# A change to a kernel

A Trainium2 kernel in raw Bass. Each change is traced through the code before it is run; then its result is given, and at the end why.

## The inputs

From the reference program:

~~~python
D_MODEL = 1024
BATCH = 1
SEQ = 256
DEPTH = 2
MEM_LEN = 256
HEAD_DIM = 64
DIFF_HEADS = 4
DIFF_QK = 32
DIFF_V = 2 * DIFF_QK
MLA_HEADS = 4
MLA_Q_RANK = 256
MLA_KV_RANK = 128
MLA_NOPE = 64
MLA_ROPE = 32
MLA_V = 64
SWA_Q_HEADS = 8
SWA_KV_HEADS = 2
SWA_GROUP = SWA_Q_HEADS // SWA_KV_HEADS
SWA_WINDOW = 128
D_MIX = DIFF_HEADS * DIFF_V + MLA_HEADS * MLA_V + SWA_Q_HEADS * HEAD_DIM
IN_SIZES = [DIFF_HEADS * 2 * DIFF_QK, DIFF_HEADS * 2 * DIFF_QK, DIFF_HEADS * DIFF_V,
            MLA_Q_RANK, MLA_KV_RANK, MLA_ROPE,
            SWA_Q_HEADS * HEAD_DIM, SWA_KV_HEADS * HEAD_DIM, SWA_KV_HEADS * HEAD_DIM]
D_IN = sum(IN_SIZES)
IN_SPLITS = [int(v) for v in np.cumsum(IN_SIZES)[:-1]]
X_HEADS = 4
X_HEAD_DIM = D_MODEL // X_HEADS
D_FF = -(-8 * D_MODEL // (3 * 256)) * 256
N_ALIBI = DIFF_HEADS + SWA_Q_HEADS
QBLK = 128
ROPE_THETA = 10000.0
EPS = 1e-6
CTX_LEN = 256
GRID_W = 64
N_HEADS = 16
HEAD_DIM_2 = D_MODEL // N_HEADS
D_FF_2 = 2816
N_MIXERS = 2
def setup_inputs(seed=0):
    out = dict(first_inputs(seed))
    for name, value in second_inputs(seed + 1).items():
        if name != "x":
            out[name + "_2"] = value
    return out
def setup_inputs(seed=0):
    import zlib
    import numpy as np
    out = dict(_drawn_inputs(seed))
    spreads = {}
    factors = {'g_mix_post': 2.783,
     'diff_head_g': 3.191,
     'mla_q_norm_g': 8.0,
     'mla_kv_norm_g': 8.0,
     'g_x_pre': 3.321,
     'g_x_post': 3.268,
     'g_ffn_pre': 3.0,
     'g_ffn_post': 4.174,
     'ctx_2': 200.0,
     'ada_b_2': 3.881,
     'na_rpb_2': 64.0,
     'c_ctx_2': 8.0}
    for name, (base, spread) in spreads.items():
        noise = np.random.default_rng([zlib.crc32(name.encode()), seed]).standard_normal(out[name].shape)
        drawn = base * np.exp(spread * noise) if base else spread * noise
        out[name] = jnp.asarray(drawn.astype(out[name].dtype))
    for name, factor in factors.items():
        out[name] = (out[name] * factor).astype(out[name].dtype)
    return out
~~~

## The kernel

This version passes the check below. Parts that the changes do not touch are left out, as marked.

~~~python
import math
from contextlib import ExitStack, contextmanager
import numpy as np
import concourse.bass as bass
from concourse import mybir
ALU = mybir.AluOpType
ACT = mybir.ActivationFunctionType
F32 = mybir.dt.float32
F32R = mybir.dt.float32r
I32 = mybir.dt.int32
AX = mybir.AxisListType.X
P = 128
D = 1024
SEQ = 256
T = SEQ // P
KC = D // P
# ... lines 17 to 23 stand in the diff
D_IN = 1952
IN_GW = D_IN // 4
EPS = 1e-6
AQ, AK, AV, CQ, CKV, KR, WQ, WK, WV = 0, 256, 512, 768, 1024, 1152, 1184, 1696, 1824
DIFF_H, DIFF_D, DIFF_V = 4, 32, 64
MLA_H, NOPE, ROPE, MLA_V = 4, 64, 32, 64
MLA_D = NOPE + ROPE
SWA_H, SWA_D = 8, 64
X_H, X_D = 4, 256
NA_H, NA_D, GRID = 16, 64, 64
# ... lines 34 to 56 left out
HALF_FIRST = 3
# ... lines 58 to 94 left out
class Known:
    def __init__(self, eng, sems):
        self.eng, self.sems = eng, sems
# ... lines 98 to 100 left out
    def at(self, s, value):
        assert value > 0, (s, value)
        if self.turn is None:
            return value
        assert s in self.steps, s
        return self.turn * self.steps[s] + value
# ... lines 107 to 109 left out
    def up(self, s, k=1):
        self.n[s] += k
        self.newest = s
        return self.sems[s], k
# ... lines 114 to 116 left out
    def turns(self, times, **steps):
        before = dict(self.n)
        self.steps, self.newest = steps, None
        with self.eng.Fori(0, times) as i:
            self.turn = i
            yield i
        self.turn = None
        for s, v in self.n.items():
            got = v - before[s]
            assert got == 0 or got == steps.get(s, 0), (s, got, steps.get(s))
            self.n[s] = before[s] + times * got
def spread(ap, n, at=1):
    dims = [tuple(x) for x in ap.ap]
    return bass.AP(ap.tensor, ap.offset, dims[:at] + [(0, n)] + dims[at:])
def build(nc, ins, out):
    ctx = ExitStack()
# ... lines 133 to 141 stand in the diff
        h_hi = sb("h_hi", [P, KC, SEQ], F32R)
        h_lo = sb("h_lo", [P, KC, SEQ], F32R)
        rows = sb("rows", [P, 3, D])
        keysT = sb("keysT", [P, KC, SEQ])
        vals = sb("vals", [P, T, D])
        ident = sb("ident", [P, P])
        cols = sb("cols", [P, N_COLS])
# ... lines 149 to 203 left out
            ("band", [P, T, SEQ], F32), ("csig", [P, KC, 2], F32), ("lam_t", [P, 4, DIFF_D], F32))
        ps = ctx.enter_context(nc.psum_tensor("ps", [P, 8, 512], F32))
        ada_m = nc.dram_tensor("ada_m", (DEPTH, 2, 9 * D), F32, kind="Internal").ap()
        rpb_w = nc.dram_tensor("rpb_w", (NA_H, GRID, 7, GRID), F32, kind="Internal").ap()
# ... lines 208 to 214 stand in the diff
            "taken",
            "turned",
            "affine",
            "affine_s",
            "split_hi",
            "split_lo",
# ... lines 221 to 267 left out
        sems = {s: ctx.enter_context(nc.semaphore(s)) for s in sem_names}
# ... lines 269 to 279 left out
        def mixer_maps():
# ... lines 281 to 289 left out
            for h in range(MLA_H):
                maps.append(dict(
# ... lines 292 to 294 left out
                    both=None if h % 2 else o[:, :, 256 + h * MLA_V:256 + (h + 2) * MLA_V]))
            for h in range(SWA_H):
                kv, p0 = h // 4, (h % 2) * 64
                maps.append(dict(
# ... lines 299 to 302 left out
                    both=None if h % 2 else o[:, :, 512 + h * SWA_D:512 + (h + 2) * SWA_D]))
# ... lines 304 to 309 left out
        def na_maps():
            maps = []
            for pair, t, c in ((pair, t, c) for pair in range(NA_H // 2) for t in range(T) for c in range(2)):
                h, p0 = 2 * pair + c, c * NA_D
                maps.append(dict(
# ... lines 315 to 320 left out
                    both=None if c else qkv[:, t:t + 1, h * NA_D:(h + 2) * NA_D]))
# ... lines 322 to 401 left out
        def ada_vectors(g):
            return 2 if g < ADA_BOTH else 1
# ... lines 404 to 419 left out
        def _(sp):
            my = Known(sp, sems)
            group = [0]
            stored = [0]
            asked = []
# ... lines 425 to 427 left out
                made[0] += 1
            def start():
                for dst, src in ((x[:, :, :], ins["x"][0].rearrange("(t p) d -> p t d", p=P)),
# ... lines 431 to 464 stand in the diff
                extra = extra or {}
                def unit(at):
                    u = my.n["units"]
# ... lines 468 to 482 stand in the diff
                        extra[done]()
# ... lines 484 to 504 stand in the diff
                stream("na_w_qkv" if w == "na_w_kv" else w, first, 4 * groups)
            def kv_weights(w):
                stream(w, 0, KV_UNITS)
                n_kv[0] = my.n["units"]
            def products_y(w, keys=False, ada_load=False, sums=False, done=0):
# ... lines 510 to 512 left out
                extra = ada_extra([3 if keys else 0])
                if keys:
                    extra[3] = lambda had=extra[3], u=n_kv[0]: (sp.wait_ge(sems["w_used"], my.at("w_used", u)), had())
                stream(w, 0, 8, extra, rolled=False)
            def ffn_in(w, rms=False, ada=False):
                if not ada:
                    stream(w, 0, 4 * FG)
                    return
                stream(w, 0, 4, rolled=False)
                src, u0, g0 = ins[w], my.n["units"], group[0]
# ... lines 523 to 543 stand in the diff
            def ada_rows(part):
                if part == 0:
                    for j in range(7):
                        src = bass.AP(ins["na_rpb_2"].tensor, (4 + j) * RPB_W + 15,
                                      [(RPB_H * RPB_W, NA_H), (-1, GRID), (1, GRID)])
                        sp.dma_start(rpb_w[:, :, j, :], src).then_inc(sems["rpb_out"], 16)
                sp.wait_ge(sems["ada_stored"], 16 * ADA_GROUPS * (part + 1))
                for s, (layer, who) in (((0, (0, 0)), (1, (0, 1))), ((2, (1, 0)),))[part]:
                    sp.dma_start(mrow[:, s, :],
                                        ada_m[layer, who].rearrange("(v p) -> v p", p=P)).then_inc(*my.up("mrow_in", 16))
# ... lines 554 to 558 left out
            def load_tables():
                ada_store()
                sp.wait_ge(sems["ada_steps"], my.at("ada_steps", my.n["ada_steps"] + KC * ada_vectors(ADA_GROUPS * DEPTH - 1)))
                sp.wait_ge(sems["rpb_out"], 16 * 7)
                sp.dma_start(mask_n[:, :, :], ins["na_mask"]).then_inc(sems["na_in"], 16)
                sp.dma_start(ada_land[:, 1, T * SEQ:T * SEQ + 128], ins["na_rope"]).then_inc(sems["na_in"], 16)
# ... lines 565 to 571 stand in the diff
                def biases():
                    for h in range(NA_BIAS, NA_H):
# ... lines 574 to 580 stand in the diff
                sp.wait_ge(sems["x_new"], my.next("x_new", T * made[0]))
                sp.dma_start(out[0].rearrange("(t p) d -> p t d", p=P), x[:, :, :]).then_inc(*my.up("out_stored", 16))
                sp.wait_ge(sems["out_stored"], my.at("out_stored", 16))
            forward({
                "start": start, "products": products, "products_in": lambda l: stream(f"w_in{l}", 0, 16), "kv_weights": kv_weights,
# ... lines 586 to 590 left out
        def _(pool):
            my = Known(pool, sems)
            pool.memset(land[:, :, :], 0.0).then_inc(*my.up("zeroed"))
            def lo():
# ... lines 595 to 597 left out
                pool.wait_ge(sems["hi_ready"], my.next("hi_ready"))
                for half in (slice(0, UW // 2), slice(UW // 2, UW)):
                    done = pool.tensor_tensor(w_lo[:, slot, half], land[:, slot, half], w_hi[:, slot, half].bitcast(F32), ALU.subtract)
                done.then_inc(*my.up("lo_ready"))
            seen = [0]
            def los(until):
                count = min(until, UNITS) - my.n["units"]
                if count >= 2 * RING:
                    with my.turns(count // RING, units=RING, hi_ready=RING, lo_ready=RING):
                        for _ in range(RING):
                            lo()
                    count %= RING
                for _ in range(count):
                    lo()
# ... lines 612 to 630 left out
                    ins_ = pool.tensor_tensor(heads[t], heads[t], spread(ghead[:, l, :], DIFF_H), ALU.mult)
                ins_.then_inc(*my.up("o_done"))
            def mask(h):
                slot = f"bias_in{h % NA_BIAS}"
# ... lines 635 to 641 stand in the diff
                units(4 * NA_GROUPS)
            def attend(which, l):
                if which == "mixer":
# ... lines 645 to 651 stand in the diff
                "products": lambda w, groups, width, dst, **kw: units(4 * groups), "products_y": lambda w, **kw: units(8),
                "products_in": lambda l: units(16), "kv_weights": lambda w: units(KV_UNITS), "products_q": lambda w: units(8),
                "products_na": products_na, "attend": attend, "ffn_in": lambda w, **kw: units(4 * FG),
                "ffn_out": lambda w, **kw: units(FC),
            })
            los(UNITS)
        @block.scalar
        def _(act):
# ... lines 660 to 665 left out
            def split(count):
                def unit():
                    u = n["units"]
                    n["units"] += 1
                    slot = u % RING
                    act.wait_ge(sems[f"landed{slot}"], my.at(f"landed{slot}", 16 * (u // RING + 1)))
                    if u - RING + 1 > 0:
                        act.wait_ge(sems["w_used"], my.at("w_used", u - RING + 1))
                    act.activation(w_hi[:, slot, :], land[:, slot, :], ACT.Copy).then_inc(*my.up("hi_ready"))
                count = min(count, UNITS - n["units"])
                while count and (my.turn is not None or n["units"] < RING or count < 2 * RING):
                    unit()
                    count -= 1
                if count >= 2 * RING:
                    with my.turns(count // RING, units=RING, w_used=RING, hi_ready=RING,
                                  **{f"landed{s}": 16 for s in range(RING)}):
                        for _ in range(RING):
                            unit()
                    count %= RING
                for _ in range(count):
                    unit()
# ... lines 687 to 711 left out
            def products(w, groups, width, dst, then=None):
# ... lines 713 to 726 left out
                split(3)
                n["w_used"] += 4 * groups
                act.wait_ge(sems["w_used"], my.at("w_used", n["w_used"]))
                high(2)
# ... lines 731 to 737 stand in the diff
                    act.wait_ge(sems["ada_steps"], ada_steps_of(10 * l))
                for kp in range(KC // 2):
                    act.wait_ge(sems["turned"], my.next("turned"))
                    for c in range(2):
                        k = 2 * kp + c
                        gain = G_MEM + 8 * l + k
# ... lines 744 to 750 stand in the diff
                for t in range(T):
                    act.activation(z[:, 0, 384 * t:384 * t + 256], zin[:, t, CQ:CQ + 256], ACT.Square,
# ... lines 753 to 759 stand in the diff
                        copy_pair(dst[:, 2 * kp:2 * kp + 2, :], kp, scale)
                for dst, units, scale in ((keysT, (2, 1, 5), 1.0), (qT_n, (1, 2, 5), NA_D ** -0.5), (kT_n, (1, 2, 1), 1.0)):
                    split(units[0])
                    copies(dst, (0, 1), scale)
                    split(units[1])
                    copies(dst, (2, 3), scale)
                    split(units[2])
# ... lines 767 to 787 left out
            def ffn_in(w, rms=False, ada=False):
                if rms:
                    act.wait_ge(sems["rstd"], my.at("rstd", n["rstd"]))
                def silu(g):
                    act.wait_ge(sems["w_used"], my.next("w_used", 4))
                    act.wait_ge(sems["taken"], my.at("taken", n["taken"]))
                    n["taken"] += 1
                    for t in range(T):
                        done = act.activation(sg[:, t, :], group_out(g, t, 0, 256), ACT.Silu,
                                              scale=stat[:, R_X + t:R_X + t + 1] if rms else 1.0)
                    done.then_inc(*my.up("silu_ready"))
                def split_hid(g, at):
# ... lines 800 to 813 stand in the diff
                want = n["made"] - (T - 1 - t)
                if n["x_new"] < want:
                    act.wait_ge(sems["x_new"], my.next("x_new", want - n["x_new"]))
            def load_rows(what):
                residual()
                for slot, (name, *at) in enumerate(what):
                    if name == "ada":
                        layer, who, v = at
                        want = 16 * ADA_GROUPS * (layer + 1)
                        if n["ada_stored"] < want:
                            act.wait_ge(sems["ada_stored"], my.next("ada_stored", want - n["ada_stored"]))
# ... lines 825 to 829 left out
            def mla_weights(l):
                act.dma_start(wq_up[:, :, :], ins["mla_w_q_up"][l].rearrange("(k p) n -> p k n", p=P)).then_inc(*my.up("mla_w_in", 16))
                act.dma_start(wkv_up[:, :], ins["mla_w_kv_up"][l]).then_inc(*my.up("mla_w_in", 16))
            def load_io(name):
                act.dma_start(io[:, :, :], ins[name][0].rearrange("(t p) d -> p t d", p=P)).then_inc(sems["io_in"], 16)
# ... lines 835 to 843 left out
            def halves(src, gain=None, mod=None, folded=None):
# ... lines 845 to 859 left out
                def high(i):
# ... lines 861 to 866 left out
                    act.activation(half_of(h_hi, i), turned_bank(i), ACT.Copy).then_inc(*my.up("split_hi"))
                return affine, high
            def make_h(src, gain=None, mod=None, folded=None):
                affine, high = halves(src, gain, mod, folded)
                for i in range(4):
                    if gain is None and i % 2:
                        affine(i)
                    high(i)
# ... lines 875 to 881 stand in the diff
                n["made"] += T
            def square_y(t, half):
                act.activation(rows[:, 1 + t, half * GW:(half + 1) * GW], bank(2 * t + half), ACT.Square,
                               accum_out=stat[:, R_SQ[t] + half:R_SQ[t] + half + 1]).then_inc(*my.up("squares"))
            def rms(units, early=False, gain=None):
                n["made"] += T
                n["w_used"] += units
                if early:
                    act.wait_ge(sems["w_used"], my.at("w_used", n["w_used"] - 4))
# ... lines 891 to 898 left out
                act.wait_ge(sems["w_used"], my.at("w_used", n["w_used"]))
# ... lines 900 to 943 left out
            def turn_o(name):
                for kp in range(KC // 2):
                    act.wait_ge(sems["turned"], my.next("turned"))
                    act.activation(flat(h_hi[:, 2 * kp:2 * kp + 2, :]), bank(TURN + kp), ACT.Copy).then_inc(*my.up("split_hi"))
                n["split_lo"] += KC // 2
            def o_hi(kp):
                act.wait_ge(sems["turned"], my.next("turned"))
                act.activation(flat(h_hi[:, 2 * kp:2 * kp + 2, :]), bank(TURN_O_BANK[kp]), ACT.Copy).then_inc(*my.up("split_hi"))
            def copy_pair(dst, kp, scale=1.0):
                act.wait_ge(sems["turned"], my.next("turned"))
# ... lines 954 to 957 left out
            def mixer_prep(l):
                for c in range(3):
                    gain = G_MQ + 2 * l + c if c < 2 else G_MKV + l
                    act.wait_ge(sems["turned"], my.next("turned"))
# ... lines 962 to 969 left out
                for kp in range(4):
                    dst = (q96T, k96T)[kp // 2]
                    act.wait_ge(sems["turned"], my.next("turned"))
# ... lines 973 to 1034 left out
            def conv():
                a0 = n["affine"]
                for kp in range(KC // 2 + 1):
                    if kp < KC // 2:
                        act.wait_ge(sems["turned"], my.next("turned"))
# ... lines 1040 to 1044 left out
                    if kp:
                        act.wait_ge(sems["affine"], my.next("affine"))
                        k = kp - 1
                        act.activation(flat(h_hi[:, 2 * k:2 * k + 2, :]), flat(aff[:, k % 2, :, :]), ACT.Copy).then_inc(*my.up("split_hi"))
# ... lines 1049 to 1058 left out
        def _(dve):
            my = Known(dve, sems)
            n = my.n
            ada_at = [0]
# ... lines 1063 to 1156 left out
                    dve.wait_ge(sems["split_hi"], my.next("split_hi"))
# ... lines 1158 to 1175 left out
                dve.wait_ge(sems["split_hi"], my.next("split_hi"))
# ... lines 1177 to 1190 left out
                    dve.wait_ge(sems["w_used"], my.next("w_used", 4))
# ... lines 1192 to 1195 left out
                dve.wait_ge(sems["w_used"], my.next("w_used", 4))
# ... lines 1197 to 1214 left out
                    dve.wait_ge(sems["split_hi"], my.next("split_hi"))
# ... lines 1216 to 1225 left out
                dve.wait_ge(sems["w_used"], my.at("w_used", n["w_used"] + 4))
# ... lines 1227 to 1259 left out
            def ffn_in(w, rms=False, ada=False):
# ... lines 1261 to 1263 left out
                    dve.wait_ge(sems["silu_ready"], my.next("silu_ready"))
# ... lines 1265 to 1274 left out
                times = (FG - 1) // 2
                both = ada_vectors(ada_at[0])
                sums = dict(ada_steps=KC * both, ada_mm=1, ada_sum=1, ada_bias_in=16 * both, ada_stored=16,
# ... lines 1278 to 1344 left out
                    dve.wait_ge(sems["w_used"], my.at("w_used", n["w_used"] + units - 4))
# ... lines 1346 to 1354 left out
                dve.wait_ge(sems["w_used"], my.next("w_used", units))
# ... lines 1356 to 1450 left out
                        dve.tensor_tensor(one["both"].rearrange("p t (c d) -> p c t d", c=2), got, spread(inv, d, 3),
                                          ALU.mult).then_inc(*my.up("o_taken", 2))
# ... lines 1453 to 1482 left out
                dve.wait_ge(sems["split_hi"], my.next("split_hi"))
                dve.tensor_tensor(h_lo[:, 2 * kp:2 * kp + 2, :], bank(TURN_O_BANK[kp]).rearrange("p (a b) -> p a b", a=2),
                                         h_hi[:, 2 * kp:2 * kp + 2, :].bitcast(F32), ALU.subtract).then_inc(*my.up("split_lo"))
            def products_na():
                dve.wait_ge(sems["na_in"], my.next("na_in", 32))
                dve.wait_ge(*my.last())
                for g in range(4):
                    dve.wait_ge(sems["w_used"], my.next("w_used", 4))
                    rope_out(g % 2, product_columns("qkv", g, GW))
                product_out(4)
            def product_out(g):
                dve.wait_ge(sems["w_used"], my.next("w_used", 4))
# ... lines 1495 to 1520 left out
            def conv():
# ... lines 1522 to 1540 left out
                for kp in range(KC // 2 + 1):
                    if kp < KC // 2:
                        convolve(kp)
                    if kp:
                        k = kp - 1
                        dve.wait_ge(sems["split_hi"], my.next("split_hi"))
                        dve.tensor_tensor(h_lo[:, 2 * k:2 * k + 2, :], aff[:, k % 2, :, :],
                                                 h_hi[:, 2 * k:2 * k + 2, :].bitcast(F32), ALU.subtract).then_inc(*my.up("split_lo"))
            def ada_sums():
                g = ada_at[0]
                both = ada_vectors(g)
                for k in range(KC):
                    if k % 2 == 0:
                        dve.wait_ge(sems[f"ada_in{k // 2}"], my.next(f"ada_in{k // 2}", 16))
                    if k == KC - 1 and g > 0:
                        dve.wait_ge(sems["ada_mm"], my.at("ada_mm", n["ada_mm"]))
                    w = ada_land[:, k // 2, (k % 2) * GW:(k % 2 + 1) * GW]
                    for who in range(both):
# ... lines 1559 to 1563 left out
                        else:
                            dve.wait_ge(sems["ada_steps"], my.at("ada_steps", n["ada_steps"] - both + 1))
                            ins_ = dve.scalar_tensor_tensor(to, w, c, acc, ALU.mult, ALU.add)
                        ins_.then_inc(*my.up("ada_steps"))
            def ada_rows_out():
                g = ada_at[0]
                ada_at[0] += 1
                dve.wait_ge(sems["ada_mm"], my.next("ada_mm"))
                dve.wait_ge(sems["ada_bias_in"], my.next("ada_bias_in", 16 * ada_vectors(g)))
                if g > 0:
                    dve.wait_ge(sems["ada_stored"], my.next("ada_stored", 16))
                dve.tensor_tensor(ada_o[:, :], ps[0:2, ADA_OUT, :], ada_b[:, :], ALU.add).then_inc(*my.up("ada_sum"))
# ... lines 1576 to 1599 left out
        def _(pe):
# ... lines 1601 to 1603 left out
            ada_at = [0]
# ... lines 1605 to 1628 left out
            def group(banks, width, new=False, after=None):
                for j in range(4):
                    if new:
                        pe.wait_ge(sems["split_lo"], my.at("split_lo", n["split_lo"] - 3 + j))
                    u = n["units"]
                    n["units"] += 1
                    pe.wait_ge(sems["lo_ready"], my.at("lo_ready", u + 1))
                    for a in range(2):
                        k = 2 * j + a
                        done = product(u, a, k, h_hi, h_lo, [[(bank(b, width), 0)] for b in banks], width, k == 0, k == KC - 1)
                    done.then_inc(*my.up("w_used"))
                    if after and j in after:
                        after[j]()
            def group_by_tile(banks, width, fresh=False, after=None):
                u = n["units"]
                n["units"] += 4
                for t in range(T):
# ... lines 1646 to 1648 left out
                    for j in range(4):
                        if t == 0:
                            pe.wait_ge(sems["lo_ready"], my.at("lo_ready", u + j + 1))
                        if fresh and j % 2 == 0:
                            pe.wait_ge(sems["split_lo"], my.at("split_lo", n["split_lo"] - 3 + 2 * t + j // 2))
# ... lines 1654 to 1658 left out
                        if t:
                            done.then_inc(*my.up("w_used"))
# ... lines 1661 to 1664 left out
            def kv_unit(i):
# ... lines 1666 to 1670 left out
                pe.wait_ge(sems["lo_ready"], my.at("lo_ready", u + 1))
# ... lines 1672 to 1674 left out
                done.then_inc(*my.up("w_used"))
            def row_unit(j):
                u = n["units"]
                n["units"] += 1
                pe.wait_ge(sems["lo_ready"], my.at("lo_ready", u + 1))
# ... lines 1680 to 1682 left out
                done.then_inc(*my.up("w_used"))
            def out_unit(j):
                pe.wait_ge(sems["split_lo"], my.at("split_lo", n["split_lo"] + max(j + 1, 2)))
# ... lines 1686 to 1691 left out
                        pe.wait_ge(sems["taken"], my.at("taken", n["taken"] - 1))
# ... lines 1693 to 1702 left out
                pe.wait_ge(sems["taken"], my.at("taken", n["taken"] - 1))
# ... lines 1704 to 1723 left out
                        pe.wait_ge(sems["taken"], my.at("taken", n["taken"]))
# ... lines 1725 to 1729 left out
                    pe.wait_ge(sems["taken"], my.at("taken", n["taken"] - 1))
                    group((g % 2, g % 2 + 2), GW, after=turned_in(g))
                    n["taken"] += 1
            def products(w, groups, width, dst, then=None):
# ... lines 1734 to 1736 left out
                if then:
                    for g in range(2, groups):
                        pe.wait_ge(sems["taken"], my.at("taken", n["taken"] - 1))
                        if g == groups - 1:
                            make_h(**then, now=True)
                            group_by_tile((1, 3), width)
                        else:
                            group((g % 2, g % 2 + 2), width)
# ... lines 1745 to 1755 stand in the diff
                if not done:
                    group((0, 2), GW, True)
                else:
# ... lines 1759 to 1772 left out
            def turn_hid(g):
                pe.wait_ge(sems["taken"], my.at("taken", n["taken"]))
                pe.wait_ge(sems["split_lo"], my.at("split_lo", n["split_lo"]))
                for c in range(2):
                    for t in range(T):
                        done = pe.transpose(ps[:, TURN, c * SEQ + t * P:c * SEQ + (t + 1) * P],
                                            hid[:, g % 2, t, c * P:(c + 1) * P], ident[:, :])
                done.then_inc(*my.up("turned"))
                n["split_lo"] += 1
            def ffn_in(w, rms=False, ada=False):
# ... lines 1783 to 1799 stand in the diff
                                   UW, k == 0, k == FC - 1)
                first = HALF_FIRST
                pe.wait_ge(sems["taken"], my.at("taken", n["taken"] - 1))
                u = n["units"]
                n["units"] += first
                for k in range(first):
                    pe.wait_ge(sems["lo_ready"], my.at("lo_ready", u + k + 1))
                    part(u + k, k, {0: (1,), 1: (1,)})
                pe.wait_ge(sems["taken"], my.at("taken", n["taken"]))
                for k in range(first):
                    part(u + k, k, {0: (0,), 1: (0,)}).then_inc(*my.up("w_used"))
                turn_hid(FG - 1)
                for k in range(first, FC - 4):
                    u = n["units"]
                    n["units"] += 1
                    pe.wait_ge(sems["lo_ready"], my.at("lo_ready", u + 1))
                    part(u, k, {0: (0, 1), 1: (0, 1)}).then_inc(*my.up("w_used"))
                    if k in ada:
                        ada_sum()
                pe.wait_ge(sems["split_lo"], my.at("split_lo", n["split_lo"]))
# ... lines 1820 to 1825 left out
                for half in range(2):
                    for j in range(4):
                        if half == 0:
                            pe.wait_ge(sems["lo_ready"], my.at("lo_ready", u + j + 1))
                        done = part(u + j, FC - 4 + j, {0: (half,)})
                    done.then_inc(*my.up("y_ready"))
                for j in range(4):
                    part(u + j, FC - 4 + j, {1: (0, 1)}).then_inc(*my.up("w_used"))
# ... lines 1834 to 1897 left out
                turn(pair(tile, 2 * kp * P), TURN_O_BANK[kp], "turned")
# ... lines 1899 to 1907 left out
                turn(pair(tile, col + 2 * kp * P), TURN + kp % 2, "turned")
            def turn_keys(src, col, dst):
                pe.wait_ge(sems["taken"], my.at("taken", n["taken"]))
# ... lines 1911 to 1931 left out
                pe.wait_ge(sems["taken"], my.at("taken", n["taken"] - 1))
# ... lines 1933 to 1939 left out
                pe.wait_ge(sems["taken"], my.at("taken", n["taken"]))
# ... lines 1941 to 2008 left out
                    pe.wait_ge(sems["taken"], my.at("taken", n["taken"]))
# ... lines 2010 to 2024 left out
                    pe.wait_ge(sems["taken"], my.at("taken", n["taken"]))
                    pe.wait_ge(sems["copied"], my.at("copied", n["copied"] - 4))
                else:
                    pe.wait_ge(sems["taken"], my.at("taken", n["taken"] - 1))
# ... lines 2029 to 2037 left out
                            pe.wait_ge(sems["taken"], my.at("taken", n["taken"]))
# ... lines 2039 to 2060 left out
                            pe.wait_ge(sems["taken"], my.at("taken", n["taken"]))
# ... lines 2062 to 2077 left out
                pe.wait_ge(sems["taken"], my.at("taken", n["taken"]))
# ... lines 2079 to 2092 left out
            def ada_sum():
                g = ada_at[0]
                ada_at[0] += 1
                both = ada_vectors(g)
                pe.wait_ge(sems["ada_steps"], my.next("ada_steps", KC * both))
                if g > 0:
                    pe.wait_ge(sems["ada_sum"], my.at("ada_sum", n["ada_sum"]))
                for who in range(both):
                    done = pe.matmul(ps[0:2, ADA_OUT, :], pick[:, who, :], ada_part[:, who, :], start=(who == 0), stop=(who == both - 1))
                done.then_inc(*my.up("ada_mm"))
                n["ada_sum"] += 1
            def ada_columns(part):
                pe.wait_ge(sems["ada_sum"], my.at("ada_sum", n["ada_sum"]))
# ... lines 2106 to 2116 left out
def by_columns(w, width):
    n = w.shape[-1] // width
    return np.ascontiguousarray(w.reshape(4, 2, P, n, width).transpose(3, 0, 2, 1, 4)).reshape(n * 4, P, 2 * width)
def gate_up(w):
    return by_columns(w.reshape(D, 2, FG, 256).transpose(0, 2, 1, 3).reshape(D, 2 * D_FF), GW)
def columns(*vectors):
# ... lines 2123 to 2138 left out
def kernel(**inputs):
    import concourse.bacc as _bacc
    from concourse.bass_utils import run_bass_kernel_spmd as _run
    v = {k: np.asarray(a) for k, a in inputs.items()}
    arrays = {k: v[k] for k in ("x", "mem", "positions", "diff_lambda", "diff_head_g", "swa_sinks", "mla_w_q_up",
                                "mla_w_kv_up", "g_mix_post", "g_x_post", "g_ffn_post", "ctx_2", "ada_b_2", "ln_g_2",
                                "ln_b_2", "na_rpb_2")}
    arrays["cols"] = columns(*v["g_mix_pre"], *v["g_x_pre"], *v["g_x_mem"], *v["g_ffn_pre"], *v["mla_q_norm_g"],
                             *v["mla_kv_norm_g"], *v["sc_conv_2"][0],
                             *v["ln_g_2"].reshape(-1, D), *v["ln_b_2"].reshape(-1, D))
# ... lines 2149 to 2155 stand in the diff
        arrays[f"w_ffn_out{l}"] = v["w_ffn_out"][l].reshape(FC, P, D)
        for j in range(2):
            arrays[f"ffn_w_in_2{l}{j}"] = gate_up(v["ffn_w_in_2"][l, j])
            arrays[f"ffn_w_out_2{l}{j}"] = v["ffn_w_out_2"][l, j].reshape(FC, P, D)
    arrays["ada_w_2"] = np.concatenate([by_columns(w, GW) for w in v["ada_w_2"]])
    arrays["na_w_qkv"], arrays["na_w_out"] = by_columns(v["na_w_qkv_2"][0], GW), by_columns(v["na_w_out_2"][0], GW)
    arrays["sc_w_in"], arrays["sc_w_out"] = by_columns(v["sc_w_in_2"][0], GW), by_columns(v["sc_w_out_2"][0], GW)
    arrays.update(constants())
    arrays = {k: np.ascontiguousarray(a) for k, a in arrays.items()}
    nc = _bacc.Bacc("TRN2", target_bir_lowering=False, num_devices=1)
    ins = {k: nc.dram_tensor(k + "_dram", a.shape, mybir.dt.from_np(a.dtype), kind="ExternalInput").ap()
# ... lines 2167 to 2171 left out
~~~

## The check

Each version is built for the chip and then run in the instruction-level simulator with its race detector on. The run must end, and the outputs must be finite and agree with the reference within bounds. A version can fail by a data race, a semaphore race, a deadlock, NaN or inf, wrong values, a read of memory that it has not written, or a refusal by the build. The simulator fills memory that was never written with NaN and refuses most reads of bytes that still belong to an earlier tile.

## Change 1, to the kernel above

~~~diff
--- before.py
+++ after.py
@@ -17,7 +17,7 @@
 DEPTH = 2
 GW = 512
 UW = 1024
-RING = 4
+RING = 6
 D_FF = 2816
 FC = D_FF // P
 FG = D_FF // 256
@@ -133,9 +133,10 @@
     with ctx:
         def sb(name, shape, dt=F32, stack=ctx):
             return stack.enter_context(nc.sbuf_tensor(name, shape, dt))
-        land = sb("land", [P, RING, UW])
+        with ExitStack() as below:
+            land = sb("land", [P, RING, UW], F32, below)
+        w_lo = sb("w_lo", [P, RING, UW], F32R)
         w_hi = sb("w_hi", [P, RING, UW], F32R)
-        w_lo = sb("w_lo", [P, RING, UW], F32R)
         x = sb("x", [P, T, D])
         io = sb("io", [P, T, D])
         z = sb("z", [P, T, D])
@@ -208,7 +209,7 @@
         sem_names = [
             "start_x",
             "start_in",
-            "landed0", "landed1", "landed2", "landed3",
+            *(f"landed{j}" for j in range(RING)),
             "hi_ready",
             "lo_ready",
             "w_used",
@@ -431,34 +432,31 @@
                                  (ident[:, :], ins["ident"]), (cols[:, :], ins["cols"])):
                     sp.dma_start(dst, src).then_inc(sems["start_x"], 16)
                 sp.wait_ge(sems["zeroed"], my.next("zeroed"))
-            def ada_unit(g, j, at=None):
+            def ada_unit(g, j):
                 if g > 0:
                     sp.wait_ge(sems["ada_steps"], my.at("ada_steps", my.n["ada_steps"] + (2 * j + 2) * ada_vectors(g - 1)))
-                src = ins["ada_w_2"][g * 4 + j] if at is None else ins["ada_w_2"][bass.ds(at * 4 + (g * 4 + j), 1), :, :].rearrange("o p w -> p (o w)")
-                sp.dma_start(ada_land[:, j, :], src).then_inc(*my.up(f"ada_in{j}", 16))
-            def ada_columns_of(g, at):
+                sp.dma_start(ada_land[:, j, :], ins["ada_w_2"][g * 4 + j]).then_inc(*my.up(f"ada_in{j}", 16))
+            def ada_columns_of(g):
                 layer, c = divmod(g, ADA_GROUPS)
-                if at is None:
-                    return layer, slice(c * GW, (c + 1) * GW)
-                return layer, bass.ds(at * GW + c * GW, GW)
-            def ada_store(at=None):
+                return layer, slice(c * GW, (c + 1) * GW)
+            def ada_store():
                 g = stored[0]
                 stored[0] += 1
-                layer, columns = ada_columns_of(g, at)
+                layer, columns = ada_columns_of(g)
                 sp.wait_ge(sems["ada_sum"], my.next("ada_sum"))
                 sp.dma_start(ada_m[layer, :, columns], ada_o[:, :]).then_inc(*my.up("ada_stored", 16))
-            def ada_bias(g, at=None):
-                layer, columns = ada_columns_of(g, at)
+            def ada_bias(g):
+                layer, columns = ada_columns_of(g)
                 for who in range(ada_vectors(g)):
                     sp.dma_start(ada_b[who:who + 1, :], ins["ada_b_2"][layer:layer + 1, columns]).then_inc(*my.up("ada_bias_in", 16))
-            def ada_begin(g, j, at=None):
-                ada_unit(g, j, at)
+            def ada_begin(g, j):
+                ada_unit(g, j)
                 if g > 0 and j == 3:
                     my.n["ada_steps"] += KC * ada_vectors(g - 1)
-            def ada_finish(g, at=None):
+            def ada_finish(g):
                 if stored[0] < g:
-                    ada_store(at)
-                ada_bias(g, at)
+                    ada_store()
+                ada_bias(g)
             def stream(w, first, count, extra=None, rolled=True):
                 src = ins[w]
                 width = src.shape[2]
@@ -468,15 +466,15 @@
                     my.n["units"] += 1
                     slot = u % RING
                     if u - RING + 1 > 0:
-                        sp.wait_ge(sems["lo_ready"], my.at("lo_ready", u - RING + 1))
+                        sp.wait_ge(sems["w_used"], my.at("w_used", u - RING + 1))
                     sp.dma_start(land[:, slot, 0:width], at).then_inc(*my.up(f"landed{slot}", 16))
                 done = 0
                 if asked:
-                    while done < RING:
+                    while done < asked[0][0]:
                         unit(src[first + done])
                         done += 1
                     while asked:
-                        asked.pop(0)()
+                        asked.pop(0)[1]()
                 while done < count and (not rolled or my.n["units"] < RING or count - done < RING):
                     unit(src[first + done])
                     if done in extra:
@@ -484,21 +482,21 @@
                     done += 1
                 times = (count - done) // RING
                 if times:
-                    with my.turns(times, units=RING, lo_ready=RING, **{f"landed{s}": 16 for s in range(RING)}) as i:
+                    with my.turns(times, units=RING, w_used=RING, **{f"landed{s}": 16 for s in range(RING)}) as i:
                         for j in range(RING):
                             unit(src[bass.ds(i * RING + (first + done + j), 1), :, :].rearrange("o p w -> p (o w)"))
                     done += times * RING
                 while done < count:
                     unit(src[first + done])
                     done += 1
-            def ada_extra(starts):
+            def ada_extra(starts, lag=4):
                 extra = {}
                 for start in starts:
                     g = group[0]
                     group[0] += 1
                     for j in range(4):
                         extra.setdefault(start + j, []).append(lambda g=g, j=j: ada_begin(g, j))
-                    extra.setdefault(start + 4, []).append(lambda g=g: ada_finish(g))
+                    extra.setdefault(start + lag, []).append(lambda g=g: ada_finish(g))
                 return {at: (lambda steps=steps: [step() for step in steps]) for at, steps in extra.items()}
             def products(w, groups, width, dst, then=None):
                 first = 8 if w == "na_w_kv" else 0
@@ -523,21 +521,18 @@
                 times = (FG - 1) // 2
                 both = ada_vectors(g0)
                 assert ada_vectors(g0 + times - 1) == ada_vectors(g0 - 1) == both and stored[0] == g0 - 1
-                with my.turns(times, units=8, lo_ready=8, ada_steps=KC * both, ada_sum=1, ada_stored=16, ada_bias_in=16 * both,
-                              **{f"ada_in{j}": 16 for j in range(4)}, **{f"landed{s}": 32 for s in range(RING)}) as i:
+                for i in range(times):
                     for k in range(8):
                         u = my.n["units"]
                         my.n["units"] += 1
-                        sp.wait_ge(sems["lo_ready"], my.at("lo_ready", u - RING + 1))
-                        sp.dma_start(land[:, u % RING, :], src[bass.ds(i * 8 + (4 + k), 1), :, :].rearrange("o p w -> p (o w)")
-                                     ).then_inc(*my.up(f"landed{u % RING}", 16))
+                        sp.wait_ge(sems["w_used"], my.at("w_used", u - RING + 1))
+                        sp.dma_start(land[:, u % RING, :], src[i * 8 + 4 + k]).then_inc(*my.up(f"landed{u % RING}", 16))
                         if k < 4:
-                            ada_begin(g0, k, i)
-                    ada_finish(g0, i)
+                            ada_begin(g0 + i, k)
+                    ada_finish(g0 + i)
                 group[0] += times
-                stored[0] += times - 1
             def ffn_out(w, ada=(), columns=None, then=None):
-                extra = ada_extra([at - 5 for at in ada])
+                extra = ada_extra([at - 5 for at in ada], 6)
                 if columns is not None:
                     extra[FC - 10] = lambda had=extra.get(FC - 10), n=columns: (had and had(), ada_rows(n))
                 stream(w, 0, FC, extra, rolled=not extra)
@@ -565,7 +560,7 @@
                 for h in range(NA_BIAS):
                     load_bias(h)
             def na_tables():
-                asked.append(load_tables)
+                asked.append((4, load_tables))
             def attend(which, l):
                 before = my.n["max_ready"]
                 my.n["max_ready"] += len(MAPS[which][0]())
@@ -574,7 +569,7 @@
                         sp.wait_ge(sems["max_ready"], my.at("max_ready", before + 2 * T * ((h - NA_BIAS) // 2 + 1)))
                         load_bias(h)
                 if which == "na":
-                    asked.append(biases)
+                    asked.append((RING, biases))
             def store_x():
                 sp.wait_ge(sems["rpb_out"], my.at("rpb_out", 16 * 7))
                 sp.wait_ge(sems["ada_stored"], my.at("ada_stored", my.n["ada_stored"]))
@@ -635,7 +630,7 @@
                 pool.wait_ge(sems[slot], my.next(slot, 64))
                 pool.tensor_tensor(bias_n(h), bias_n(h), mask_n[:, :, :], ALU.add).then_inc(*my.up("bias_ready"))
             def products_na():
-                los(seen[0] + RING)
+                los(seen[0] + 4)
                 pool.wait_ge(sems["na_in"], my.next("na_in", 32))
                 for h in range(NA_BIAS):
                     mask(h)
@@ -645,7 +640,7 @@
                     los(seen[0] + 2)
                     diff_norm(l)
                 elif which == "na":
-                    los(seen[0] + RING)
+                    los(seen[0] + 4)
                     for h in range(NA_BIAS, NA_H):
                         mask(h)
             forward({
@@ -731,7 +726,7 @@
                 high(3)
                 split(1)
             def products_in(l):
-                split(2 * RING)
+                split(8)
                 if l == 0:
                     tables()
                 else:
@@ -744,7 +739,7 @@
                         done = act.activation(m_hi[:, k, :], ps[:, TURN + kp, c * SEQ:(c + 1) * SEQ], ACT.Copy, scale=cols[:, gain:gain + 1])
                     done.then_inc(*my.up("split_hi"))
                 n["split_lo"] += KC // 2
-                split(RING)
+                split(4)
                 n["w_used"] += 16
                 n["taken"] += 4
                 act.wait_ge(sems["taken"], my.at("taken", n["taken"] - 1))
@@ -753,7 +748,7 @@
                                           accum_out=stat[:, 16 + t:17 + t]).then_inc(*my.up("mla_sq"))
                     act.activation(z[:, 0, 384 * t + 256:384 * (t + 1)], zin[:, t, CKV:CKV + P], ACT.Square,
                                           accum_out=stat[:, 18 + t:19 + t]).then_inc(*my.up("mla_sq"))
-                split(RING)
+                split(4)
             def products_na():
                 def copies(dst, of, scale):
                     for kp in of:
@@ -800,14 +795,11 @@
                     act.wait_ge(sems["turned"], my.next("turned"))
                     act.activation(flat(hid_hi[:, at, :]), bank(TURN), ACT.Copy).then_inc(*my.up("split_hi"))
                 split(4)
-                with my.turns((FG - 1) // 2, units=8, w_used=8, taken=2, hi_ready=8, silu_ready=2, turned=2, split_hi=2,
-                              **{f"landed{s}": 32 for s in range(RING)}) as i:
-                    for g in (0, 1):
-                        silu(g)
-                        split(4)
-                        split_hid(g, bass.ds(i * 4 + 2 * g, 2))
+                for g in range(FG - 1):
+                    silu(g)
+                    split(4)
+                    split_hid(g, slice(2 * g, 2 * g + 2))
                 silu(FG - 1)
-                split(HALF_FIRST)
                 split_hid(FG - 1, slice(2 * (FG - 1), 2 * FG))
                 n["split_lo"] += FG
             def residual(t=T - 1):
@@ -875,7 +867,7 @@
             def ffn_out(w, ada=(), columns=None, then=None):
                 if columns is not None:
                     n["turned_v"] += 1
-                split(FC - 4 - HALF_FIRST)
+                split(FC - 4)
                 if then:
                     make_h(**then)
             def renew():
@@ -1745,11 +1737,10 @@
                         n["taken"] += 1
                     free_by("taken", n["taken"] - 1)
                     return
-                with my.turns(groups // 2 - 1, units=8, lo_ready=8, w_used=8, taken=2):
-                    for g in range(2):
-                        pe.wait_ge(sems["taken"], my.at("taken", n["taken"] - 1))
-                        group((g, g + 2), width)
-                        n["taken"] += 1
+                for g in range(2, groups):
+                    pe.wait_ge(sems["taken"], my.at("taken", n["taken"] - 1))
+                    group((g % 2, g % 2 + 2), width)
+                    n["taken"] += 1
             def products_y(w, keys=False, ada_load=False, sums=False, done=0):
                 pe.wait_ge(sems["taken"], my.at("taken", n["taken"]))
                 after = {}
@@ -1783,17 +1774,13 @@
                 group_by_tile((0, 2), GW, fresh=True)
                 turn_free()
                 n["taken"] += 1
-                times = (FG - 1) // 2
-                sums = dict(ada_steps=KC * ada_vectors(ada_at[0]), ada_mm=1, ada_sum=1) if ada else {}
-                with my.turns(times, units=8, lo_ready=8, w_used=8, taken=2, split_lo=2, turned=2, **sums):
-                    for g in range(2):
-                        pe.wait_ge(sems["taken"], my.at("taken", n["taken"] - 1))
-                        group((1 - g, 3 - g), GW)
-                        turn_hid(g)
-                        n["taken"] += 1
-                    if ada:
+                for g in range(1, FG):
+                    pe.wait_ge(sems["taken"], my.at("taken", n["taken"] - 1))
+                    group((g % 2, g % 2 + 2), GW)
+                    turn_hid(g - 1)
+                    n["taken"] += 1
+                    if ada and g % 2 == 0:
                         ada_sum()
-                        ada_at[0] += times - 1
             def ffn_out(w, ada=(), columns=None, then=None):
                 def part(u, k, outs):
                     return product(u, 0, k, hid_hi, hid_lo, {t: [(bank(2 * t + half), half * GW) for half in of] for t, of in outs.items()},
@@ -2149,7 +2136,7 @@
     arrays["ccol"] = np.stack([v["c_2"][0].reshape(KC, P), v["c_ctx_2"].reshape(KC, P)]).transpose(2, 1, 0)
     arrays["pos_cols"] = v["positions"].reshape(T, P).T
     for l in range(DEPTH):
-        arrays[f"w_in{l}"] = by_columns(v["w_in"][l], IN_GW)
+        arrays[f"w_in{l}"] = np.pad(by_columns(v["w_in"][l], IN_GW), ((0, 0), (0, 0), (0, UW - 2 * IN_GW)))
         for name in ("w_out", "w_xq", "w_xkv", "w_xo"):
             arrays[f"{name}{l}"] = by_columns(v[name][l], GW)
         arrays[f"w_ffn_in{l}"] = gate_up(v["w_ffn_in"][l])
~~~

### Trace

1. The hunks, in order.
   - `RING` 4 to 6.
   - `land` moves to an `ExitStack` that closes at once, then `w_lo` is allocated, then `w_hi`.
   - Semaphores `landed0..5`.
   - SP ada helpers lose `at`.
   - SP `unit` waits on `w_used`, not `lo_ready`; `asked` carries a count; the rolled loop's step names change; `ada_extra` gets `lag`.
   - SP `ffn_in` is unrolled; `ffn_out` uses lag 6.
   - `asked` counts are 4 and `RING`; Pool uses `seen[0] + 4`.
   - ACT `products_in` uses literal 8, 4, 4. ACT `ffn_in` is unrolled and drops `split(HALF_FIRST)`; `ffn_out` splits `FC - 4`.
   - PE `products` and `ffn_in` are unrolled.
   - `w_in` is padded from 976 to 1024 columns.

2. Space. Each slot is 4096 bytes per partition. Before: three buffers of 4 slots, 49152 bytes. After: `w_lo` reuses the bytes of `land`, and two buffers of 6 slots are 49152 bytes. The total is unchanged. `sb` already takes a `stack` argument for allocations scoped this way.

3. Does the overlay destroy data? For unit u, slot u%6, the DMA fills `land`, ACT copies it to `w_hi`, and Pool computes `w_lo = land - w_hi` over the same elements and dtype width. Each output element replaces only its own input, and the two halves are disjoint. ACT's read is finished before `hi_ready`, which Pool awaits. Nothing printed reads `land` after Pool. This closes on `pool.wait_ge(sems["hi_ready"], ...)`.

4. Is the refill ordered? Unit 6 waits `w_used >= 1`, and unit 20 waits `w_used >= 15`, meaning unit 14, the same slot 2, is done. PE increments on a unit's last matmul, and the Trainium skill's TensorE page says matmuls start and complete in program order. That matmul waited for `lo_ready`, which follows ACT and Pool. All earlier accesses to the bytes are covered. The old `lo_ready` wait would have been wrong here; it is gone from every printed refill.

5. Semaphore counts. In SP's rolled loop six units advance `w_used` by 6 and each `landed` by 16, and `at` adds `turn * 6`. `n["w_used"]` does not change on SP, so `turns` sees `got == 0`. ACT's `16 * (u // RING + 1)` rises by 16 per six units. The next increment of a `landed` semaphore follows `w_used`, hence follows ACT's wait. One fill per semaphore is in flight, as the Trainium skill's DMA page demands.

6. Slots against loops of 8. Eight units shift the slot by 2 modulo 6, so a rolled body would name wrong slots. SP, ACT and PE `ffn_in` and PE `products` are unrolled. The remaining printed rolled weight loops step by `RING`. DVE names no weight slot in its printed lines.

7. PE `ffn_in`. Old first turn: banks (1,3), `turn_hid(0)`; then (0,2), `turn_hid(1)`; then `ada_sum`. New g=1 gives (1,3), `turn_hid(0)`; g=2 gives (0,2), `turn_hid(1)`, `ada_sum`. The last, g=10, gives (0,2), `turn_hid(9)`, fifth sum. `ada_sum` advances `ada_at` itself, so five calls match the old total.

8. SP `ffn_in`. With i=0 and k=0..7 the sources are 4..11; the last, i=4, are 36..43. `ada_begin(g0 + i, k)` names the rows the register form named. `ada_finish(g0 + i)` stores group g0+i-1, since `stored[0] == g0 - 1` at the start; five stores raise it by 5, the same total as before.

9. Can SP's tighter wait close a cycle there? `ada_in3` for pair i is issued after unit 8i+7, which needs `w_used >= B+8i+2` (B is the first unit of the phase). Those units belong to group 2i, which needs only earlier groups taken. The finish after unit 8i+11 needs `w_used >= B+8i+6`, before PE's sum of that pair. No cycle.

10. ACT's dropped `split(HALF_FIRST)` is the sharpest question. PE waits for `lo_ready` of the first three `ffn_out` units (44, 45, 46) before `turn_hid(FG - 1)`, and ACT now waits for that turn before splitting more. If ACT entered `ffn_in` with no lead, 4+40 splits end at unit 43 and this hangs. The lead must be found.

11. In ACT `products`, the wait for all `4 * groups` uses stands before `split(1)`. Units used must already be split, so that split belongs to the next phase: ACT runs ahead. `split(3)` with `split(1)` makes four, and `count = min(count, UNITS - n["units"])` caps a lead at the end of the stream. The FFN balance: 44, then 18, is 62, and four more make 66 = 44+22. With lead 4 the loop ends having split unit 47, so PE has 44..46 without the removed call. The exact entry count for every `ffn_in` is in omitted lines.

12. At lead 4, ACT `ffn_out` then splits units 48..65, three turns of six. Unit 48 needs `w_used >= 43`, and unit 65 needs 60; PE reaches both without these units. Total splits: 47+15 before, 44+18 after.

13. `lag` 6 in `ffn_out`. PE sums at k in 3..17, so a finish at `at + 1` is at most 18, inside the 22-unit stream. At a shared index an earlier group's finish precedes the next group's begin. Could `ada_rows` at index 12 wait for a store that moved behind it? Yes, if the needed finish came from `at` 12 or 13. The `ada` tuples are omitted; no printed line places one there.

14. `asked`. Tables go after 4 units, and the fourth needs `w_used >= base-2`; Pool prepares 4 and waits for `na_in`. Biases go after 6 units, the sixth needing `w_used >= base`, meaning earlier phases are finished. Pool needs only four of these before the masks, and SP's last two landings do not need Pool. No cycle is printed.

15. Other SP extras. In `products_y` with `keys` the last ada load follows unit 6, needing `w_used >= B+1`, and the finish is at index 7, below 8. DVE's place for these sums is omitted.

16. Padding. `by_columns` gives [16,128,976]; 48 zero columns follow both 488-wide halves, leaving their offsets alone. DMA width becomes 1024, so the tail in every slot is written before ACT's full copy. DRAM shape comes from `a.shape`.

17. ACT `products_in`: 8, 4, 4 equal the old `2 * RING`, `RING`, `RING`. Pool's 4 equals the old value too.

18. Weighing. No race, bad operand, space or value fault follows from the printed lines. The riskiest new access is the DMA into bytes PE reads as `w_lo`, closed by `sp.wait_ge(sems["w_used"], my.at("w_used", u - RING + 1))`. Two residual hang risks rest on omitted lines: ACT's lead at `ffn_in`, and the `ada` positions against index 12. The forecast is a pass, with a hang the likeliest alternative.

Verdict before the run: it passes the check (chance of passing: 80 in 100).

### Result

The version passed the check.

## Why change 1 passed

A near version read memory that it had not written, or went out of bounds:

~~~text
RuntimeError: Attempt to read data for sbuf tensor land (id: 6) accessed memory that's potentially conflicting with
  - w_lo (line 135, 
~~~

From that version to this one (the hunks that bear on the fault; 8 others are left out):

~~~diff
--- before.py
+++ after.py
@@ -2138,5 +2137,5 @@
     arrays["pos_cols"] = v["positions"].reshape(T, P).T
     for l in range(DEPTH):
-        arrays[f"w_in{l}"] = by_columns(v["w_in"][l], IN_GW)
+        arrays[f"w_in{l}"] = np.pad(by_columns(v["w_in"][l], IN_GW), ((0, 0), (0, 0), (0, UW - 2 * IN_GW)))
         for name in ("w_out", "w_xq", "w_xkv", "w_xo"):
             arrays[f"{name}{l}"] = by_columns(v[name][l], GW)
~~~

The easiest break is the tail of a slot during `w_in`. `stream` writes only `land[:, slot, 0:width]`, while ACT copies `land[:, slot, :]` and Pool subtracts both halves up to `UW`. Unpadded, `w_in` has width 2 * 488 = 976, so columns 976 to 1023 (192 bytes) are not refilled. In the kernel before the change, `land` had bytes of its own and `pool.memset(land[:, :, :], 0.0)` kept those tails defined. With `w_lo` over `land`, Pool's first pass over a slot turns the tail into `w_lo` data, and a later 976-wide refill leaves it so.

The near version lacks `np.pad`, and its message names a read of `land` conflicting with `w_lo`. That the access was ACT's copy of such a tail is likely; the message gives no instruction. Padding makes width 1024, so each DMA rewrites all the bytes read. The eight other differing hunks are not printed, so what they change cannot be read here.

The overwriting itself is ordered by `sp.wait_ge(sems["w_used"], my.at("w_used", u - RING + 1))`: the last matmul of the slot's former unit is done before refill. The deciding rule, that every byte read through `land` must have been written as `land` since `w_lo` last took it, comes from the message and the check's description, applied to the code's extents.

On a chip. No chip run of this version is shown, and a pass in the simulator leaves that open.

The trace in hindsight. The forecast was right. Step 16 closed the risk the near version met: "the tail in every slot is written before ACT's full copy". Steps 3 and 4 closed the overlay's ordering, though step 18 ranked the refill's ordering above the tail.

Step 12 is false in "PE reaches both without these units": unit 65 needs `w_used` 60, hence units up to 59, and at lead 4 units 48 to 59 belong to that same split. It holds because each unit needs only units at least six earlier.

Steps 11, 13 and 15 leaned on omitted lines: ACT's entry lead, the `ada` positions, DVE's place for sums. The pass settles in the simulator that none of them hangs; the exact lead stays unprinted.

To carry over. When a landing buffer is made to share bytes with a result computed from it, compare each DMA's written width with the width its consumers read, for every source streamed. A start-up memset no longer covers a narrow source's tail once the result has overwritten it.
